# A change to a kernel

A Trainium2 kernel in Tile for eight cores. Each change is traced through the code before it is run; then its result is given, and at the end why.

## The inputs

From the reference program:

~~~python
D_MODEL = 1024
BATCH = 1
SEQ = 512
DEPTH = 2
RET_HEAD_DIM = 128
RET_WIDTH = D_MODEL // 2
RET_HEADS = RET_WIDTH // RET_HEAD_DIM
HGRN_HEAD_DIM = 128
HGRN_WIDTH = D_MODEL - RET_WIDTH
HGRN_HEADS = HGRN_WIDTH // HGRN_HEAD_DIM
MIX_WIDTH = RET_WIDTH + HGRN_WIDTH
IN_WIDTHS = [RET_WIDTH] * 4 + [HGRN_WIDTH] * 5
IN_COLS = sum(IN_WIDTHS)
RET_CHUNK = 128
HGRN_CHUNK = 64
ROPE_BASE = 10000.0
N_EXPERTS = 16
CAPACITY_FACTOR = 2
EXPERT_FF = 1024
NORM_EPS = 1e-6
kernel_name = "hymba_style_retention_hgrn2_expert_choice_encoder"
_drawn_inputs = setup_float32
def setup_float32(seed: int = 0) -> dict:
    key = jax.random.key(0)
    ks = jax.random.split(key, 14)
    f32 = jnp.float32
    x = jax.random.normal(ks[0], (BATCH, SEQ, D_MODEL), f32)
    norm1_g = 1.0 + 0.02 * jax.random.normal(ks[1], (DEPTH, D_MODEL), f32)
    w_in = jax.random.normal(ks[2], (DEPTH, D_MODEL, IN_COLS), f32) * D_MODEL ** -0.5
    ret_norm_g = 1.0 + 0.02 * jax.random.normal(ks[3], (DEPTH, RET_WIDTH), f32)
    hgrn_norm_g = 1.0 + 0.02 * jax.random.normal(ks[4], (DEPTH, HGRN_WIDTH), f32)
    w_out = jax.random.normal(ks[5], (DEPTH, MIX_WIDTH, D_MODEL), f32) * MIX_WIDTH ** -0.5
    lower_bounds = 0.1 * jax.random.normal(ks[6], (DEPTH, HGRN_WIDTH), f32)
    norm2_g = 1.0 + 0.02 * jax.random.normal(ks[7], (DEPTH, D_MODEL), f32)
    w_router = jax.random.normal(ks[8], (DEPTH, D_MODEL, N_EXPERTS), f32) * D_MODEL ** -0.5
    w_gate = jax.random.normal(ks[9], (DEPTH, N_EXPERTS, D_MODEL, EXPERT_FF), f32) * D_MODEL ** -0.5
    w_up = jax.random.normal(ks[10], (DEPTH, N_EXPERTS, D_MODEL, EXPERT_FF), f32) * D_MODEL ** -0.5
    w_down = jax.random.normal(ks[11], (DEPTH, N_EXPERTS, EXPERT_FF, D_MODEL), f32) * EXPERT_FF ** -0.5
    final_norm_g = 1.0 + 0.02 * jax.random.normal(ks[12], (D_MODEL,), f32)
    return {"x": x, "norm1_g": norm1_g, "w_in": w_in, "ret_norm_g": ret_norm_g,
            "hgrn_norm_g": hgrn_norm_g, "w_out": w_out, "lower_bounds": lower_bounds,
            "norm2_g": norm2_g, "w_router": w_router, "w_gate": w_gate, "w_up": w_up,
            "w_down": w_down, "final_norm_g": final_norm_g}
def setup_float32(seed=0):
    import zlib
    import numpy as np
    out = dict(_drawn_inputs(seed))
    spreads = {}
    factors = {'ret_norm_g': 8.966,
     'hgrn_norm_g': 8.664,
     'lower_bounds': 7.022,
     'final_norm_g': 8.324,
     'norm2_g': 4.857}
    for name, (base, spread) in spreads.items():
        noise = np.random.default_rng([zlib.crc32(name.encode()), seed]).standard_normal(out[name].shape)
        drawn = base * np.exp(spread * noise) if base else spread * noise
        out[name] = __import__('jax').numpy.asarray(drawn.astype(out[name].dtype))
    for name, factor in factors.items():
        out[name] = (out[name] * factor).astype(out[name].dtype)
    return out
def setup_inputs():
    return {k: jnp.asarray(v).astype(jnp.bfloat16) for k, v in setup_float32(0).items()}
~~~

## The kernel

This version passes the check below. Parts that the changes do not touch are left out, as marked.

~~~python
import math
import numpy as np
import ml_dtypes
from contextlib import ExitStack
from concourse import mybir
import concourse.bass as bass
BF = mybir.dt.bfloat16
F16 = mybir.dt.float16
F32 = mybir.dt.float32
AF = mybir.ActivationFunctionType
OP = mybir.AluOpType
AX = mybir.AxisListType
SYNC = mybir.DependencyInfo(mybir.DependencyClass.Sync, mybir.DependencyReason.DATA)
G8 = [list(range(8))]
ALL = ("core_a", "core_b", "hbm")
TINY = 2.0 ** -126
def input_shard_spec():
    return {
        "w_gate": (None, ALL, None, None),
        "w_up": (None, ALL, None, None),
        "w_down": (None, ALL, None, None),
    }
def core_tables():
# ... lines 24 to 26 left out
    for c in range(8):
        p, h = c // 2, c % 2
        lg = math.log1p(-(2.0 ** (-5.0 - p)))
        D = np.exp(lg * np.abs(a[:, None] - a[None, :])) * 128.0 ** -0.5
        D = D.reshape(2, 128, 256).transpose(1, 0, 2).reshape(128, 512)
# ... lines 32 to 47 left out
    return np.stack(f).astype(np.float32), np.stack(b).astype(ml_dtypes.bfloat16)
def shared_tables():
    a = np.arange(128)
    s, t = a[:, None], a[None, :]
    u = np.arange(32)[None, :]
    b16 = (s % 32) // 16 == u // 16
    masks = [b16 & (s % 32 <= u), b16 & (s % 32 >= u)]
    pair = (s % 64) == (t % 64)
    cols = np.stack([a % 64, np.full(128, 1 / 128.0), np.full(128, 1e-6)], 1)
    f = np.concatenate([pair, cols] + masks, 1).astype(np.float32)
    b = np.concatenate([s == t, np.ones((128, 64)), (s < t) * TINY], 1).astype(ml_dtypes.bfloat16)
    return f, b
def kernel(tc, ins, outs):
    nc = tc.nc
    V, A, P, T, S = nc.vector, nc.scalar, nc.gpsimd, nc.tensor, nc.sync
    pid = nc.partition_id()
    head = pid // 2
# ... lines 65 to 71 left out
    def gate(dma, after):
        if after is not None:
            tc.add_manual_dep(dma.ins, after.ins.name, SYNC, reason="dma slot")
        return dma
    with tc.sbuf_pool(name="sb", bufs=1) as sb, tc.psum_pool(name="ps", bufs=8) as pp, ExitStack() as stack:
        mp = stack.enter_context(tc.sbuf_pool(name="mix0", bufs=1))
        def ps(name="ps"):
            return pp.tile([128, 512], F32, name=name, tag="ps")
        def load_tables_set(after=None):
            if after is None:
                A.preload_act_table_set("natural_log_exp_and_others")
            else:
                with tc.issue_after(after.ins):
                    A.preload_act_table_set("natural_log_exp_and_others")
        load_tables_set()
        warmB = sb.tile([128, 512], BF, name="warmB")
        warm0 = V.memset(warmB[:], 1.0)
        def warm(n, after):
            q = ps("warm")
            for j in range(n):
                gate(T.matmul(q[:], warmB[:, 0:128], warmB[:], start=True, stop=True), after if j == 0 else None)
        xin = mp.tile([128, 2, 1024], BF, name="xin", tag="big")
        cb = sb.tile([128, 320], BF, name="cb")
        g8 = sb.tile([8, 128], BF, name="g8")
        A.dma_start(out=cb[:], in_=cb_d[:, :])
        for t in range(2):
            S.dma_start(out=xin[:, t, :], in_=ins["x"][0, bass.ds(256 * hf + 128 * t, 128), :])
        A.dma_start(out=g8[:], in_=ins["norm1_g"][0].rearrange("(k p) -> k p", p=128))
        idB, onesB, NL = cb[:, 0:128], cb[:, 128:192], cb[:, 192:320]
        WIN_ORDER = (5, 6, 4, 1, 2, 7, 0, 8, 3)
        def load_win(l, after=None, mid=None, w=None, part=(0, 9)):
            if w is None:
                w = sb.tile([128, 8, 9, 128], BF, name="win", tag="W")
            src = ins["w_in"][l].rearrange("(k p) c -> p k c", p=128)
            for j in range(*part):
                g = WIN_ORDER[j]
                o = head * 128 + g * 512
                if j == 4 and mid is not None:
                    mid()
                gate(S.dma_start(out=w[:, :, j, :], in_=src[:, :, bass.ds(o, 128)]), after)
            return w
        def load_wout(l, y, after=None):
            w = sb.tile([128, 4, 1024], BF, name="wout", tag="W") if (l, y) == (1, 0) else mp.tile([128, 4, 1024], BF, name="wout", tag=f"wout{y}")
            gate(S.dma_start(out=w[:], in_=ins["w_out"][l, 512 * y:512 * y + 512, :].rearrange("(k p) c -> p k c", p=128)), after)
            return w
        KEYS = [(u, e, f) for f in range(2) for u in range(2) for e in range(2)] + [(2, e, f) for f in range(2) for e in range(2)]
        NMS = ("w_gate", "w_up", "w_down")
        wexp = [{}, {}]
        def load_half(l, n, pool, bufs, after, part=(0, 8)):
            u, e, f = KEYS[n]
            if part[0] == 0:
                wexp[l][KEYS[n]] = pool.tile([128, 8, 512], BF, name="wexp", tag="wexp", bufs=bufs)
            ks = slice(*part)
            gate(S.dma_start(out=wexp[l][KEYS[n]][:, ks, :],
                             in_=ins[NMS[u]][l, e].rearrange("(k p) c -> p k c", p=128)[:, ks, f * 512:(f + 1) * 512]), after)
        ccf = sb.tile([128, 1286], F32, name="ccf")
        win = load_win(0, mid=lambda: S.dma_start(out=ccf[:], in_=ccf_d[bass.ds(pid, 1), :, :].rearrange("o p f -> p (o f)")))
        cs = sb.tile([128, 195], F32, name="cs")
        S.dma_start(out=cs[:], in_=cs_d[:, :])
        ccb = sb.tile([48, 386], BF, name="ccb")
        S.dma_start(out=ccb[:], in_=ccb_d[bass.ds(pid, 1), 0:48, :].rearrange("o p f -> p (o f)"))
        cosT, sinT = ccf[:, 0:256], ccf[:, 256:512]
        h1c, h0c, sgn = (ccf[:, 512 + j:513 + j] for j in range(3))
# ... lines 135 to 137 left out
        pairM = cs[:, 0:128]
        iota64, inv128, epsc = cs[:, 128:129], cs[:, 129:130], cs[:, 130:131]
        mA = cs[:, 131:195].rearrange("p (d t) -> p d t", d=2)
        selB = [ccb[:, e * 128:(e + 1) * 128] for e in range(2)]
        selS, sel2 = ccb[:, 256:384], ccb[:, 384:386]
        for n in range(3):
            load_half(0, n, sb, 9, None)
        xb = sb.tile([128, 512], BF, name="xb", tag="xb")
        for c in range(2):
            for z in range(2):
                S.dma_start(out=xb[c * 64 + z * 32:c * 64 + z * 32 + 32, :], in_=ins["x"][0, bass.ds(256 * z + 32 * pid, 32), c * 512:(c + 1) * 512])
        colb = sb.tile([128, 6], BF, name="colb")
        for l in range(2):
            for j, nm in enumerate(("ret_norm_g", "hgrn_norm_g")):
                S.dma_start(out=colb[:, 2 * l + j:2 * l + j + 1], in_=ins[nm][l, bass.ds(head * 128, 128)].rearrange("(p o) -> p o", o=1))
        wrt = sb.tile([128, 2, 8, 16], BF, name="wrt")
        wr = [wrt[:, l] for l in range(2)]
        g2t = sb.tile([128, 2, 512], BF, name="g2t")
        g2 = [g2t[:, l] for l in range(2)]
        g1t = sb.tile([128, 512], BF, name="g1t")
        gft = sb.tile([128, 512], BF, name="gft")
        def load_router():
            S.dma_start(out=wrt[:], in_=ins["w_router"].rearrange("l (k p) c -> p l k c", p=128))
            for c in range(2):
                S.dma_start(out=g2t[c * 64:(c + 1) * 64], in_=ins["norm2_g"][:, c * 512:(c + 1) * 512].partition_broadcast(64))
        def load_late(after):
            for t, src in ((g1t, ins["norm1_g"][1]), (gft, ins["final_norm_g"])):
                for c in range(2):
                    gate(S.dma_start(out=t[c * 64:(c + 1) * 64, :], in_=src[c * 512:(c + 1) * 512].partition_broadcast(64)), after)
            for l in range(2):
                gate(S.dma_start(out=colb[:, 4 + l:5 + l], in_=ins["lower_bounds"][l, bass.ds(head * 128, 128)].rearrange("(p o) -> p o", o=1)), after)
        onesF = sb.tile([128, 256], F32, name="onesF")
        P.memset(onesF[:], 1.0)
        h = sb.tile([128, 512], F32, name="h")
        junk = sb.tile([128, 512], F32, name="junk")
        colf = sb.tile([128, 6], F32, name="colf")
        idF = sb.tile([128, 128], F32, name="idF")
        idH = sb.tile([128, 128], F16, name="idH")
        lb1 = sb.tile([128, 2], F32, name="lb1")
        def rstd_of(acc_ap, n, nparts=128):
            r = sb.tile([128, 1], F32, name="rstd", tag="rstd", bufs=3)
            A.activation(r[:], acc_ap, AF.Ln, scale=1.0 / n, bias=epsc)
            A.activation(r[:], r[:], AF.Exp, scale=-0.5)
            return r
        def norm_scale():
            ss = sb.tile([128, 2], F32, name="ss", tag="ss", bufs=2)
            q = ps()
            for w in range(2):
                A.activation(junk[:, w * 256:(w + 1) * 256], h[:, w * 256:(w + 1) * 256], AF.Square, accum_out=ss[:, w:w + 1])
                T.matmul(q[:, 0:1], pairM, ss[:, w:w + 1], start=(w == 0), stop=(w == 1))
            return rstd_of(q[:, 0:1], 1024)
        HALVES = (slice(0, 256), slice(256, 512))
        def gained(gb, pool, E):
            t = pool.tile([128, 512], F32, name="hg", tag="xf")
            for sl in HALVES:
                E.tensor_tensor(t[:, sl], h[:, sl], gb[:, sl], OP.mult)
            return t
        def transposed(hl, make, dst, after=None):
            for a in range(2):
                for w, sl in enumerate(HALVES):
                    q = pp.tile([128, 2, 128], BF, name="psT", tag="ps")
# ... lines 199 to 207 left out
                if after is not None:
                    after(a)
        def exchange(*parts):
            with tc.collective(replica_groups=G8, shared_outs=[p[0] for p in parts], sems=len(parts)) as c:
                incs = [c.remote_dma_broadcast_einops(dst, src, remote_sem=sem, **kw) for sem, (dst, src, kw) in zip(c.sems, parts)]
                for sem, inc, p in zip(c.sems, incs, parts):
                    c.wait_inc(sem, inc, acquire=[p[0]])
        GATHER = dict(repeat="R p f -> S p R f")
        TO_ALL = dict(rearrange="R p S f -> S p R f")
        for l in range(2):
            if l == 1:
                mp = stack.enter_context(tc.sbuf_pool(name="mix1", bufs=1))
            QK = mp.tile([128, 2, 2, 256], F32, name="QK")
            P.memset(QK[:], 0.0)
            xa = mp.tile([128, 2, 8, 256], BF, name="xa", tag="xa")
            if l == 0:
                r4 = sb.tile([128, 2], F32, name="r4")
                gcol = sb.tile([128, 8], F32, name="gcol")
                epsc0 = sb.tile([128, 1], F32, name="epsc0")
                rowR = mp.tile([128, 256], F32, name="rowR")
                dg = mp.tile([128, 2, 128], F32, name="dg", tag="gz")
                V.memset(epsc0[:], 1e-6)
                warm(8, warm0)
                gp8 = pp.tile([128, 8], BF, name="gp8", tag="ps")
                T.transpose(gp8[:], g8[:], idB[0:8, 0:8])
                V.tensor_copy(gcol[:], gp8[:])
                for t in range(2):
                    q = pp.tile([128, 8, 128], BF, name="psT", tag="ps")
                    for k in range(8):
                        T.transpose(q[:, k, :], xin[:, t, k * 128:(k + 1) * 128], idB)
                    sqj = mp.tile([128, 1024], BF, name="sqj", tag="xA")
                    A.activation(sqj[:], xin[:, t, :], AF.Square, accum_out=r4[:, t:t + 1])
                    xg32 = mp.tile([128, 8, 128], F32, name="xg32", tag=("exs", "post")[t])
# ... lines 241 to 251 left out
            else:
                allT = mp.tile([128, 2, 8, 8, 32], BF, name="allT", tag="allT")
                hl = mp.tile([128, 2, 512], BF, name="hl", tag="xL", bufs=2)
                xT = mp.tile([128, 2, 4, 2, 8, 32], BF, name="xT", tag="big")
                hg = gained(g1t, mp, V)
                r1 = norm_scale()
                xf = mp.tile([128, 512], F32, name="xf", tag="em")
                def make(a, sl):
                    if a == 0:
                        if sl.start == 0:
                            V.tensor_scalar(hl[:, 0, sl], hg[:, sl], r1[:], None, OP.mult)
                        else:
                            A.activation(hl[:, 0, sl], hg[:, sl], AF.Copy, scale=r1[:])
                            V.tensor_scalar(xf[:], hg[:], r1[:], None, OP.mult)
                    else:
                        V.tensor_tensor(hl[:, 1, sl], xf[:, sl], hl[:, 0, sl], OP.subtract)
                def copies(a):
                    x1 = xT[:, a, 0].rearrange("p z k i -> p (z k i)")
                    A.activation(xT[:, a, 1].rearrange("p z k i -> p (z k i)"), x1, AF.Copy)
                    V.tensor_copy(xT[:, a, 2:4].rearrange("p q z k i -> p q (z k i)"), x1.unsqueeze(1).to_broadcast([128, 2, 512]))
                transposed(hl, make, lambda a, j: xT[:, a, 0, :, j:8:4, :].rearrange("p z c i -> p c z i"), copies)
                exchange(*[(allT[:, a].rearrange("p r k i -> p r (k i)"), xT[:, a].rearrange("p q z k i -> p (q z) (k i)"), TO_ALL)
                           for a in range(2)])
                for a in range(2):
                    for s in range(2):
                        src = allT[:, a, 4 * s:4 * s + 4, :, :].rearrange("p r k i -> p k r i")
                        dst = xa[:, a, :, s * 128:(s + 1) * 128].rearrange("p k (r i) -> p k r i", r=4)
                        if a == 0:
                            got = P.tensor_copy(dst, src)
                        else:
                            A.activation(dst, src, AF.Copy)
                for n in range(6):
                    load_half(1, n, sb, 9, got)
                warm(6, added)
                with tc.issue_after(got.ins):
                    P.tensor_copy(colf[:, 4:6], colb[:, 4:6])
                lbm = sb.tile([128, 1], F32, name="lbm")
                lbf = colf[:, 4:6]
                V.tensor_tensor(lbm[:], lbf[:, 0:1], lbf[:, 1:2], OP.max)
                V.tensor_scalar(lbf, lbf, lbm[:], None, OP.subtract)
                A.activation(lbf, lbf, AF.Exp)
                V.tensor_tensor(lbm[:], lbf[:, 0:1], lbf[:, 1:2], OP.add)
# ... lines 294 to 296 left out
            if l == 0:
                V.tensor_copy(idH[:], idB)
            def proj(ps_ap, g, t0, t1):
                n = 0
                for a in range(2):
                    for k in range(8):
                        rhs = xa[:, a, k, :] if l == 0 else allT[:, a, :, k, :]
                        T.matmul(ps_ap, win[:, k, g, :], rhs, start=(n == 0), stop=(n == 15))
                        n += 1
# ... lines 306 to 308 left out
            if l == 0:
# ... lines 310 to 313 left out
                rope_tab = mp.tile([128, 2, 256], F32, name="ropet", tag="xL0")
# ... lines 315 to 319 left out
            def normed(ps_ap, n, nm, tag):
                if l == 1:
                    return ps_ap
                t = mp.tile([128, 256 * n], F32, name=nm, tag=tag)
                V.tensor_tensor(t[:].rearrange("p (n t) -> p n t", n=n), ps_ap.rearrange("p (n t) -> p n t", n=n),
                                rowR[:].unsqueeze(1).to_broadcast([128, n, 256]), OP.mult)
                return t[:]
# ... lines 327 to 329 left out
            zz = mp.tile([128, 3, 768], F32, name="zz", tag="big")
# ... lines 331 to 333 left out
            q2 = mp.tile([128, 256], F32, name="q2", tag="q2")
            def sigmoid_chain(src, sl):
                V.tensor_scalar(z[:, sl], src, -40.0, None, OP.max)
                A.activation(ez[:, sl], z[:, sl], AF.Exp, scale=-1.0)
                A.activation(sg[:, sl], ez[:, sl], AF.Ln, bias=1.0)
# ... lines 339 to 349 left out
            pf = mp.tile([128, 2, 257], F32, name="pf", tag="pf")
# ... lines 351 to 356 left out
            xE = mp.tile([128, 2, 256], F32, name="xE", tag="xE")
            kE = mp.tile([128, 256], F32, name="kE", tag="kE")
            b2 = mp.tile([128, 2], F32, name="b2", tag="b2")
# ... lines 360 to 363 left out
            def rope(dst, src):
                t2 = mp.tile([128, 256], F32, name="t2", tag="t2")
                V.tensor_tensor(t2[0:64, :], src[64:128, :], sinr[64:128, :], OP.mult)
                V.tensor_tensor(t2[64:128, :], src[0:64, :], sinr[0:64, :], OP.mult)
                V.tensor_tensor(dst, src, cosr, OP.mult)
                V.tensor_tensor(dst, dst, t2[:], OP.add)
            kT = mp.tile([128, 256], F32, name="kT", tag="kT")
# ... lines 371 to 376 left out
            for s in range(2):
# ... lines 378 to 384 left out
                v = mp.tile([128, 256], F32, name=f"v{s}", tag=f"v{s}")
# ... lines 386 to 390 left out
            exs = mp.tile([128, 11, 256], F32, name="exs", tag="exs")
# ... lines 392 to 403 left out
            gz = mp.tile([128, 512], F32, name="gz", tag="gz")
            ge = mp.tile([128, 512], F32, name="ge", tag="ge")
            def silu_gate(y):
                sl = slice(256 * y, 256 * y + 256)
                V.tensor_scalar(gz[:, sl], normed(gp[:, sl], 1, "gn", "zq"), -80.0, None, OP.max)
                A.activation(ge[:, sl], gz[:, sl], AF.Exp, scale=-1.0)
                A.activation(ge[:, sl], ge[:, sl], AF.Ln, bias=1.0)
                A.activation(ge[:, sl], ge[:, sl], AF.Exp, scale=-1.0)
                gate(P.tensor_tensor(gz[:, sl], gz[:, sl], ge[:, sl], OP.mult), got_so if y == 1 else None)
            proj(gp[:, 0:256], 7, 0, 256)
            stp = ps("stp")
            for y in range(2):
                for s in range(2):
                    T.matmul(stp[:, y * 128:(y + 1) * 128], kx[:, y * 256 + s * 128:y * 256 + (s + 1) * 128],
                             vt[s][:, y * 128:(y + 1) * 128], start=(s == 0), stop=(s == 1))
            stated = A.activation(sst, stp[:, 0:256], AF.Copy)
            if l == 0:
                load_half(0, 3, sb, 9, stated, (0, 4))
            exchange((sall, sst, GATHER))
            so = mp.tile([128, 256], F32, name="so", tag="t2")
            qT = mp.tile([128, 256], F32, name="qT", tag="qT")
            rope(qT[:], qg[:, 0:256])
            qW = mp.tile([128, 256], F32, name="qW", tag="qW")
            P.tensor_tensor(qW[:], qT[:], wrow, OP.mult)
            xA = mp.tile([128, 2, 256], F32, name="xA", tag="xA")
            x2f = xA[:].rearrange("p d t -> p (d t)")
            V.tensor_tensor(xA[:].rearrange("p d (b u) -> p d b u", u=16),
                            tv.rearrange("p d (b u) -> p d b u", u=16),
                            pf[:, 0:2, 8:257:16].unsqueeze(3).to_broadcast([128, 2, 16, 16]), OP.subtract)
            V.tensor_scalar(x2f, x2f, -42.0, 42.0, OP.max, OP.min)
            ep = mp.tile([128, 2, 256], F32, name="ep", tag="ep")
            em = mp.tile([128, 2, 256], F32, name="em", tag="em")
# ... lines 436 to 448 left out
            S_ = ps("S_")
            for li, L in enumerate((16, 32, 64, 128)):
# ... lines 451 to 453 left out
                x = mp.tile([128, 2, 256], F32, name="xL", tag="xL", bufs=2)
# ... lines 455 to 459 left out
                else:
                    nm = mp.tile([128, 2], F32, name="nm", tag="nm")
# ... lines 462 to 467 left out
                else:
                    qkL = mp.tile([128, 2, 2, 256], F32, name="qkL", tag="qkL", bufs=2)
# ... lines 470 to 478 left out
                if li == 0:
                    for b in range(2):
                        for d in range(2):
                            for g in range(4):
                                c0 = b * 128 + 32 * g
                                T.matmul(S_[32 * g:32 * g + 32, b * 256 + c0:b * 256 + c0 + 32], kt[:, d, c0:c0 + 32], qt[:, d, c0:c0 + 32],
                                         start=(d == 0), stop=(d == 1))
                else:
                    for s0 in range(0, 256, 2 * L):
                        for d in range(2):
                            k0, q0 = s0 + d * L, s0 + (1 - d) * L
                            b = k0 // 128
                            T.matmul(S_[k0 - 128 * b:k0 - 128 * b + L, b * 256 + q0:b * 256 + q0 + L], kt[:, d, k0:k0 + L], qt[:, d, q0:q0 + L],
                                     start=True, stop=True)
            P.tensor_tensor(xE[:, 0, :], xE[:, 0, :], q2[:], OP.mult)
            post = mp.tile([128, 2176], F32, name="post", tag="post")
            sh = post[:, 0:512].rearrange("p (s t) -> p s t", s=2)
            sr = post[:, 512:1024].rearrange("p (s t) -> p s t", s=2)
            m1 = post[:, 1024:1152].rearrange("p (b d t) -> p b d t", d=2, b=2)
            sq = post[:, 1152:1664]
            mx = post[:, 1664:2176].rearrange("p (y t) -> p y t", y=2)
            if l == 0:
                A.activation(colf[:, 0:4], colb[:, 0:4], AF.Copy)
            rp = ps("rp")
            for s in range(2):
                T.matmul(rp[:, s * 256:(s + 1) * 256], kT[:, s * 128:(s + 1) * 128], qT[:], start=True, stop=True)
            V.tensor_tensor(sr, rp[:].rearrange("p (s t) -> p s t", s=2), Dret, OP.mult)
            got_so = P.tensor_copy(so[:], sall[:, bass.ds(2 * head + 1 - hf, 1), :].rearrange("p o f -> p (o f)"))
            V.tensor_tensor(m1, bA[:, 0:128].rearrange("p (b d t) -> p b d t", d=2, b=2),
                            mA.unsqueeze(1).to_broadcast([128, 2, 2, 32]), OP.mult)
            V.tensor_tensor(m1[:, :, 0, :], m1[:, :, 0, :], m1[:, :, 1, :], OP.add)
            for s in range(2):
                A.activation(sh[:, s, :], S_[:, s * 256:(s + 1) * 256], AF.Copy)
            dgn = post[:, 0:768].rearrange("p (b x) -> p b x", b=2)
            for g in range(4):
                rows = slice(32 * g, 32 * g + 32)
                V.tensor_tensor(dgn[rows, :, 32 * g:32 * g + 32], dgn[rows, :, 32 * g:32 * g + 32], m1[rows, :, 0, :], OP.add)
            silu_gate(0)
            proj(gp[:, 256:512], 8, 0, 256)
            if l == 0:
                load_router()
            wout = [load_wout(l, y, stated) for y in (1, 0)][::-1]
            silu_gate(1)
            gain_r, gain_h = colf[:, 2 * l:2 * l + 1], colf[:, 2 * l + 1:2 * l + 2]
            ro = ps("ro")
            for s in range(2):
                T.matmul(ro[:, 0:256], vt[s][:, 0:128], sr[:, s, :], start=(s == 0), stop=False)
            T.matmul(ro[:, 0:256], so[:, 0:128], qW[:], start=False, stop=True)
            ho = ps("ho")
            for s in range(2):
                T.matmul(ho[:, 0:256], vt[s][:, 128:256], sh[:, s, :], start=(s == 0), stop=False)
            A.activation(sq[:, 0:256], ro[:, 0:256], AF.Square)
            msq = ps("msq")
            T.matmul(msq[:, 0:256], onesF[:, 0:128], sq[:, 0:256], start=True, stop=True)
            T.matmul(ho[:, 0:256], so[:, 128:256], xE[:, 0, :], start=False, stop=True)
            rr = mp.tile([128, 256], F32, name="rr", tag="em")
            A.activation(rr[:], msq[:, 0:256], AF.Ln, scale=1.0 / 128, bias=epsc)
            A.activation(rr[:], rr[:], AF.Exp, scale=-0.5)
            V.scalar_tensor_tensor(mx[:, 0, :], ro[:, 0:256], gain_r, gz[:, 256:512], OP.mult, OP.mult)
            A.activation(sq[:, 256:512], ho[:, 0:256], AF.Square)
            msh = ps("msh")
            T.matmul(msh[:, 0:256], onesF[:, 0:128], sq[:, 256:512], start=True, stop=True)
            V.tensor_tensor(mx[:, 0, :], mx[:, 0, :], rr[:], OP.mult)
            V.scalar_tensor_tensor(mx[:, 1, :], ho[:, 0:256], gain_h, gz[:, 0:256], OP.mult, OP.mult)
            exb = mp.tile([128, 2304], F32, name="exb", tag="big")
            ab32, rb32 = exb[:, 0:768].rearrange("p (r f) -> p r f", r=8), exb[:, 768:1536].rearrange("p (r f) -> p r f", r=8)
            ab, rb = ab32.bitcast(BF), rb32.bitcast(BF)
            mr = exb[:, 1536:2048].bitcast(BF).rearrange("p (q m z i) -> p q m z i", q=4, m=4, z=2)
            mrs = exb[:, 2048:2304].rearrange("p (r i) -> p r i", r=8)
            A.activation(ab32[:, :, 64:96], msh[:, 0:256].rearrange("p (r i) -> p r i", r=8), AF.Copy)
            for y in (0, 1):
                mq = mx[:, y, :].rearrange("p (r i) -> p r i", r=8)
                hi = ab[:, :, 64 * y:64 * y + 32]
                A.activation(hi, mq, AF.Copy)
                if y == 0:
                    warm(16, None)
                packed = V.tensor_tensor(ab[:, :, 64 * y + 32:64 * y + 64], mq, hi, OP.subtract)
            exchange((rb32, ab32, TO_ALL))
            rv = rb[:, :, 0:128].rearrange("p (q z) (m i) -> p z q m i", z=2, m=4)
            mixed = V.tensor_copy(mr[:, :, :, 0, :], rv[:, 0])
            A.activation(mr[:, :, :, 1, :], rv[:, 1], AF.Copy)
            P.tensor_copy(mrs, rb32[:, :, 64:96])
            op = [ps("op0"), ps("op1")]
            for y in (1, 0):
                n = 0
                for q4 in range(4):
                    for a in range(2):
                        for c in range(2):
                            T.matmul(op[y][c * 64:(c + 1) * 64, :], mr[:, q4, 2 * y + a, :, :].rearrange("p z i -> p (z i)"),
                                     wout[y][:, q4, c * 512:(c + 1) * 512], start=(n == 0), stop=(n == 7))
                        n += 1
                if y == 1:
                    sp = ps("sp")
                    for c in range(2):
                        for q4 in range(4):
                            T.matmul(sp[c * 64:(c + 1) * 64, 0:1], mrs[:, 2 * q4:2 * q4 + 2, :].rearrange("p z i -> p (z i)"), inv128,
                                     start=(q4 == 0), stop=(q4 == 3))
                    rh = rstd_of(sp[:, 0:1], 512)
                    V.scalar_tensor_tensor(h[:], op[1][:], rh[:], (xb if l == 0 else h)[:], OP.mult, OP.add)
            V.tensor_tensor(h[:], h[:], op[0][:], OP.add)
            if l == 0:
                load_half(0, 3, sb, 9, mixed, (4, 8))
            for n in range(4, 7) if l == 0 else range(6, 9):
                load_half(l, n, sb, 9, mixed)
            stack.pop_all().close()
            with tc.sbuf_pool(name=f"moe{l}", bufs=1) as mo:
                hl2 = mo.tile([128, 2, 512], BF, name="hl2", tag="hl")
                xT2 = mo.tile([128, 2, 8, 64], BF, name="xT2", tag="xT")
                x16 = mo.tile([128, 512], F16, name="x16", tag="x16")
                xh = gained(g2[l], mo, P)
                def make2(a, sl):
                    if a == 0:
                        V.tensor_tensor(hl2[:, 0, sl], h[:, sl], g2[l][:, sl], OP.mult)
                    else:
                        V.tensor_tensor(hl2[:, 1, sl], xh[:, sl], hl2[:, 0, sl], OP.subtract)
                transposed(hl2, make2, lambda a, j: xT2[:, a, j:8:4, :].rearrange("p c (z i) -> p c z i", z=2))
                r2 = norm_scale()
                V.tensor_scalar(x16[:], xh[:], r2[:], None, OP.mult)
                xg = mo.tile([128, 8, 512], F16, name="xg", tag="xg")
# ... lines 598 to 603 left out
                af = mo.tile([64, 16], F32, name="af", tag="af")
                a3 = mo.tile([64, 3, 16], BF, name="a3", tag="a3")
                am = mo.tile([64, 2], F32, name="am", tag="am")
                top = V.reduce_max(am[:, 0:1], lg[0:64, 0:16], AX.X, negate=True)
                warm(5, top)
                V.tensor_scalar(am[:, 0:1], am[:, 0:1], r2[0:64, :], None, OP.mult)
                A.activation(af[:], lg[0:64, 0:16], AF.Exp, bias=am[:, 0:1], scale=r2[0:64, :], accum_out=am[:, 1:2])
                V.reciprocal(am[:, 1:2], am[:, 1:2])
                V.tensor_scalar(a3[:, 0, :], af[:], am[:, 1:2], None, OP.mult)
                V.scalar_tensor_tensor(af[:], af[:], am[:, 1:2], a3[:, 0, :], OP.mult, OP.subtract)
                V.tensor_copy(a3[:, 1, :], af[:])
                V.tensor_tensor(a3[:, 2, :], af[:], a3[:, 1, :], OP.subtract)
                afp = pp.tile([48, 64], BF, name="afp", tag="ps")
                T.transpose(afp[:], a3[:].rearrange("p a e -> p (a e)"), idB[0:64, 0:64])
                warm(3, None)
                aTm = mo.tile([48, 64], BF, name="aTm", tag="aTm")
                V.tensor_copy(aTm[:], afp[:])
                aT = mo.tile([48, 8, 64], BF, name="aT", tag="aT")
                exchange((aT[:], aTm[:], GATHER), (xg[:], x16[:], GATHER))
                aN = mo.tile([48, 512], BF, name="aN", tag="aN")
                seen = V.tensor_copy(aN[:].rearrange("p (z r i) -> p z r i", z=2, r=8), aT[:].rearrange("p r (z i) -> p z r i", z=2))
                if l == 0:
                    for n in range(7, 9):
                        load_half(l, n, sb, 9, seen)
                for n in range(9, 12):
                    load_half(l, n, mo, 3, seen)
                if l == 0:
                    load_late(seen)
                    win = load_win(1, seen, part=(0, 7))
                aR = aN[:]
                cp = ps("cp")
                for j in range(4):
                    T.matmul(cp[:, 2 * j:2 * j + 2], aN[:, 128 * j:128 * j + 128], sel2, start=True, stop=True)
                ac = mo.tile([128, 8], F32, name="ac", tag="ac")
                V.tensor_copy(ac[:], cp[:, 0:8])
                arp, arS = [], []
                for e in range(2):
                    ar = ps("ar")
                    T.matmul(ar[:], selB[e], aR, start=True, stop=True)
                    a_s = mo.tile([128, 512], F32, name="arS", tag="arS", bufs=2)
                    A.activation(a_s[:], ar[:], AF.Copy)
                    arp.append(ar)
                    arS.append(a_s)
                aes = ps("aes")
                T.matmul(aes[:], selS, aR, start=True, stop=True)
                rk = ps("rk")
                for j in range(4):
                    cms = []
                    for e in range(2):
                        cm = mo.tile([128, 512], BF, name="cm", tag="cm", bufs=6)
# ... lines 654 to 656 left out
                        R = P if (e, j) in ((0, 3), (1, 3), (1, 0)) else V
# ... lines 658 to 666 left out
                PT = mo.tile([128, 512], BF, name="PT", tag="PT")
                warm(2, cmp_)
                V.tensor_scalar(PT[:], rk[:], iota64, None, OP.is_equal)
                pd = [pp.tile([128, 4, 128], BF, name="pd", tag="ps") for _ in range(2)]
                PTd = mo.tile([128, 8, 2, 64], BF, name="PTd", tag="hl")
# ... lines 672 to 677 left out
                Pm = mo.tile([128, 8, 128], BF, name="Pm", tag="xf")
                A.activation(Pm[:, 0:4, :], pd[0][:], AF.Copy)
                V.tensor_copy(Pm[:, 4:8, :], pd[1][:])
                gt = mo.tile([128, 1], F32, name="gt", tag="gt")
                xe = mo.tile([128, 8, 128], F16, name="xe", tag="xe")
# ... lines 683 to 691 left out
                hid = mo.tile([128, 1024], F16, name="hid", tag="hid")
                hT = mo.tile([128, 8, 128], F16, name="hT", tag="hT")
                def gate_up(f, between=None):
                    gu = [ps("gpx"), ps("upx")]
                    for u in range(2):
                        if u == 1 and between is not None:
                            between()
                        for k in range(8):
                            for e in range(2):
                                T.matmul(gu[u][e * 64:(e + 1) * 64, :], xe[:, k, e * 64:(e + 1) * 64],
                                         wexp[l][u, e, f][:, k, :], start=(k == 0), stop=(k == 7))
                    s_ = A.activation(junk[:], gu[0][:], AF.Silu)
                    V.tensor_tensor(hid[:, f * 512:(f + 1) * 512], junk[:], gu[1][:], OP.mult)
                    return s_
                def turn(f):
                    hp = pp.tile([128, 4, 128], F16, name="hp", tag="ps")
                    for k in range(4):
                        T.transpose(hp[:, k, :], hid[:, (4 * f + k) * 128:(4 * f + k + 1) * 128], idH[:])
                    V.tensor_copy(hT[:, 4 * f:4 * f + 4, :], hp[:])
                yp = [ps("yp0"), ps("yp1")]
                def down(f, k0):
                    for k in range(k0, k0 + 4):
                        for e in range(2):
                            T.matmul(yp[f][e * 64:(e + 1) * 64, :], hT[:, k, e * 64:(e + 1) * 64],
                                     wexp[l][2, e, f][:, k, :], start=(k == 0), stop=(k == 7))
                gate_up(0)
                silu = gate_up(1, lambda: turn(0))
                down(0, 0)
                turn(1)
                down(1, 0)
                down(0, 4)
                down(1, 4)
                load_tables_set(silu)
                ydt = F16
                na = 1
                yh = mo.tile([128, na, 1024], F16, name="yh", tag="yh")
                ys = [mo.tile([128, 8, 256], ydt, name="ys", tag=tg) for tg in ("xg", "ys")]
                yr = mo.tile([128, 2, 8, 256], ydt, name="yr", tag="yr")
                for f in range(2):
                    sl = slice(f * 512, (f + 1) * 512)
                    if f == 0:
                        V.tensor_scalar(yh[:, 0, sl], yp[f][:], gt[:], None, OP.mult)
                    else:
                        A.activation(yh[:, 0, sl], yp[f][:], AF.Copy, scale=gt[:])
                for w in range(2):
                    for r2 in range(4):
                        yq = ps("yq")
                        for u in range(2):
                            r = 2 * r2 + u
                            for c in range(2):
                                T.matmul(yq[c * 64:(c + 1) * 64, u * 256:(u + 1) * 256], PTd[:, r, 0, :],
                                         yh[:, 0, c * 512 + w * 256:c * 512 + (w + 1) * 256], start=True, stop=True)
                        dst = ys[w][:, 2 * r2:2 * r2 + 2, :].rearrange("p r f -> p (r f)")
                        if r2 % 2 == 0:
                            A.activation(dst, yq[:], AF.Copy)
                        else:
                            V.tensor_copy(dst, yq[:])
                warm(8, None)
                exchange(*[(yr[:, w], ys[w][:], TO_ALL) for w in range(2)])
                for w in range(2):
                    hw = h[:, w * 256:(w + 1) * 256]
                    yt = ps("yt")
                    for r in range(8):
                        T.matmul(yt[:, 0:256], idH[:], yr[:, w, r, :], start=(r == 0), stop=(r == 7))
                    added = V.tensor_tensor(hw, hw, yt[:, 0:256], OP.add)
                    if l == 0 and w == 0:
                        load_win(1, added, w=win, part=(7, 9))
        hg = gained(gft, sb, V)
        rf = norm_scale()
        fo = sb.tile([128, 2, 256], BF, name="fo", tag="xb")
        fa = sb.tile([128, 2, 8, 256], BF, name="fa", tag="W")
        for w, sl in enumerate(HALVES):
            V.tensor_scalar(fo[:, w, :], hg[:, sl], rf[:], None, OP.mult)
        exchange(*[(fa[:, w], fo[:, w], GATHER) for w in range(2)])
        ov = outs[0][0].rearrange("(z r i) (c w f) -> w c z i r f", z=2, r=8, c=2, w=2)
        for w in range(2):
            for c in range(2):
                for z in range(2):
                    (S if z == 0 else A).dma_start(out=ov[w, c, z], in_=fa[c * 64 + z * 32:c * 64 + z * 32 + 32, w])
~~~

## The check

Each version is built for the chip and then run in the instruction-level simulator with its race detector on. The run must end, and the outputs must be finite and agree with the reference within bounds. A version can fail by a data race, a semaphore race, a deadlock, NaN or inf, wrong values, a read of memory that it has not written, or a refusal by the build. The simulator fills memory that was never written with NaN and refuses most reads of bytes that still belong to an earlier tile. Tile gives a tile its slot at its first write; tiles of one tag take their slots in the order in which the code first writes them, while other ready work may be reordered; a deadlock over slots is found when the kernel is built.

## Change 1, to the kernel above

~~~diff
--- before.py
+++ after.py
@@ -143,23 +143,24 @@
         for n in range(3):
             load_half(0, n, sb, 9, None)
         xb = sb.tile([128, 512], BF, name="xb", tag="xb")
-        for c in range(2):
-            for z in range(2):
-                S.dma_start(out=xb[c * 64 + z * 32:c * 64 + z * 32 + 32, :], in_=ins["x"][0, bass.ds(256 * z + 32 * pid, 32), c * 512:(c + 1) * 512])
         colb = sb.tile([128, 6], BF, name="colb")
-        for l in range(2):
-            for j, nm in enumerate(("ret_norm_g", "hgrn_norm_g")):
-                S.dma_start(out=colb[:, 2 * l + j:2 * l + j + 1], in_=ins[nm][l, bass.ds(head * 128, 128)].rearrange("(p o) -> p o", o=1))
+        def load_small(after):
+            for l in range(2):
+                for j, nm in enumerate(("ret_norm_g", "hgrn_norm_g")):
+                    gate(S.dma_start(out=colb[:, 2 * l + j:2 * l + j + 1], in_=ins[nm][l, bass.ds(head * 128, 128)].rearrange("(p o) -> p o", o=1)), after)
+            for c in range(2):
+                for z in range(2):
+                    gate(S.dma_start(out=xb[c * 64 + z * 32:c * 64 + z * 32 + 32, :], in_=ins["x"][0, bass.ds(256 * z + 32 * pid, 32), c * 512:(c + 1) * 512]), after)
         wrt = sb.tile([128, 2, 8, 16], BF, name="wrt")
         wr = [wrt[:, l] for l in range(2)]
         g2t = sb.tile([128, 2, 512], BF, name="g2t")
         g2 = [g2t[:, l] for l in range(2)]
         g1t = sb.tile([128, 512], BF, name="g1t")
         gft = sb.tile([128, 512], BF, name="gft")
-        def load_router():
-            S.dma_start(out=wrt[:], in_=ins["w_router"].rearrange("l (k p) c -> p l k c", p=128))
+        def load_router(after):
             for c in range(2):
-                S.dma_start(out=g2t[c * 64:(c + 1) * 64], in_=ins["norm2_g"][:, c * 512:(c + 1) * 512].partition_broadcast(64))
+                gate(S.dma_start(out=g2t[c * 64:(c + 1) * 64], in_=ins["norm2_g"][:, c * 512:(c + 1) * 512].partition_broadcast(64)), after)
+            gate(S.dma_start(out=wrt[:], in_=ins["w_router"].rearrange("l (k p) c -> p l k c", p=128)), after)
         def load_late(after):
             for t, src in ((g1t, ins["norm1_g"][1]), (gft, ins["final_norm_g"])):
                 for c in range(2):
@@ -280,7 +281,9 @@
                             got = P.tensor_copy(dst, src)
                         else:
                             A.activation(dst, src, AF.Copy)
-                for n in range(6):
+                load_win(1, got, w=win, part=(7, 9))
+                wout1 = load_wout(1, 1, got)
+                for n in range(3):
                     load_half(1, n, sb, 9, got)
                 warm(6, added)
                 with tc.issue_after(got.ins):
@@ -417,8 +420,6 @@
                     T.matmul(stp[:, y * 128:(y + 1) * 128], kx[:, y * 256 + s * 128:y * 256 + (s + 1) * 128],
                              vt[s][:, y * 128:(y + 1) * 128], start=(s == 0), stop=(s == 1))
             stated = A.activation(sst, stp[:, 0:256], AF.Copy)
-            if l == 0:
-                load_half(0, 3, sb, 9, stated, (0, 4))
             exchange((sall, sst, GATHER))
             so = mp.tile([128, 256], F32, name="so", tag="t2")
             qT = mp.tile([128, 256], F32, name="qT", tag="qT")
@@ -491,12 +492,10 @@
                             T.matmul(S_[k0 - 128 * b:k0 - 128 * b + L, b * 256 + q0:b * 256 + q0 + L], kt[:, d, k0:k0 + L], qt[:, d, q0:q0 + L],
                                      start=True, stop=True)
             P.tensor_tensor(xE[:, 0, :], xE[:, 0, :], q2[:], OP.mult)
-            post = mp.tile([128, 2176], F32, name="post", tag="post")
+            post = mp.tile([128, 1152], F32, name="post", tag="post")
             sh = post[:, 0:512].rearrange("p (s t) -> p s t", s=2)
             sr = post[:, 512:1024].rearrange("p (s t) -> p s t", s=2)
             m1 = post[:, 1024:1152].rearrange("p (b d t) -> p b d t", d=2, b=2)
-            sq = post[:, 1152:1664]
-            mx = post[:, 1664:2176].rearrange("p (y t) -> p y t", y=2)
             if l == 0:
                 A.activation(colf[:, 0:4], colb[:, 0:4], AF.Copy)
             rp = ps("rp")
@@ -516,8 +515,11 @@
             silu_gate(0)
             proj(gp[:, 256:512], 8, 0, 256)
             if l == 0:
-                load_router()
-            wout = [load_wout(l, y, stated) for y in (1, 0)][::-1]
+                load_small(stated)
+                wout = [load_wout(0, y, stated) for y in (1, 0)][::-1]
+            else:
+                load_half(1, 3, sb, 9, stated)
+                wout = [load_wout(1, 0, stated), wout1]
             silu_gate(1)
             gain_r, gain_h = colf[:, 2 * l:2 * l + 1], colf[:, 2 * l + 1:2 * l + 2]
             ro = ps("ro")
@@ -527,42 +529,39 @@
             ho = ps("ho")
             for s in range(2):
                 T.matmul(ho[:, 0:256], vt[s][:, 128:256], sh[:, s, :], start=(s == 0), stop=False)
-            A.activation(sq[:, 0:256], ro[:, 0:256], AF.Square)
+            exb = mp.tile([128, 3072], F32, name="exb", tag="big")
+            ab, rb = exb[:, 0:1024].rearrange("p (r f) -> p r f", r=8), exb[:, 1024:2048].rearrange("p (r f) -> p r f", r=8)
+            mr = exb[:, 2048:2560].bitcast(BF).rearrange("p (q m z i) -> p q m z i", q=4, m=4, z=2)
+            mrs = exb[:, 2560:2816].rearrange("p (r i) -> p r i", r=8)
+            mt = exb[:, 2816:3072].rearrange("p (r i) -> p r i", r=8)
+            def owned(ap):
+                return ap.rearrange("p (r i) -> p r i", r=8)
+            T.matmul(ho[:, 0:256], so[:, 128:256], xE[:, 0, :], start=False, stop=True)
+            warm(14, None)
+            A.activation(ab[:, :, 64:96], owned(ro[:, 0:256]), AF.Square)
+            V.scalar_tensor_tensor(ab[:, :, 0:32], owned(ro[:, 0:256]), gain_r, owned(gz[:, 256:512]), OP.mult, OP.mult)
+            A.activation(ab[:, :, 96:128], owned(ho[:, 0:256]), AF.Square)
+            packed = V.scalar_tensor_tensor(ab[:, :, 32:64], owned(ho[:, 0:256]), gain_h, owned(gz[:, 0:256]), OP.mult, OP.mult)
+            exchange((rb, ab, TO_ALL))
+            def split(src, y):
+                mh = mr[:, :, 2 * y, :, :]
+                sv = src.rearrange("p (q z) i -> p q z i", z=2)
+                A.activation(mh, sv, AF.Copy)
+                return V.tensor_tensor(mr[:, :, 2 * y + 1, :, :], sv, mh, OP.subtract)
             msq = ps("msq")
-            T.matmul(msq[:, 0:256], onesF[:, 0:128], sq[:, 0:256], start=True, stop=True)
-            T.matmul(ho[:, 0:256], so[:, 128:256], xE[:, 0, :], start=False, stop=True)
+            T.matmul(msq[:, 0:256], onesF[:, 0:128], rb[:, :, 64:96], start=True, stop=True)
+            P.tensor_copy(mrs, rb[:, :, 96:128])
+            mixed = split(rb[:, :, 32:64], 1)
             rr = mp.tile([128, 256], F32, name="rr", tag="em")
             A.activation(rr[:], msq[:, 0:256], AF.Ln, scale=1.0 / 128, bias=epsc)
             A.activation(rr[:], rr[:], AF.Exp, scale=-0.5)
-            V.scalar_tensor_tensor(mx[:, 0, :], ro[:, 0:256], gain_r, gz[:, 256:512], OP.mult, OP.mult)
-            A.activation(sq[:, 256:512], ho[:, 0:256], AF.Square)
-            msh = ps("msh")
-            T.matmul(msh[:, 0:256], onesF[:, 0:128], sq[:, 256:512], start=True, stop=True)
-            V.tensor_tensor(mx[:, 0, :], mx[:, 0, :], rr[:], OP.mult)
-            V.scalar_tensor_tensor(mx[:, 1, :], ho[:, 0:256], gain_h, gz[:, 0:256], OP.mult, OP.mult)
-            exb = mp.tile([128, 2304], F32, name="exb", tag="big")
-            ab32, rb32 = exb[:, 0:768].rearrange("p (r f) -> p r f", r=8), exb[:, 768:1536].rearrange("p (r f) -> p r f", r=8)
-            ab, rb = ab32.bitcast(BF), rb32.bitcast(BF)
-            mr = exb[:, 1536:2048].bitcast(BF).rearrange("p (q m z i) -> p q m z i", q=4, m=4, z=2)
-            mrs = exb[:, 2048:2304].rearrange("p (r i) -> p r i", r=8)
-            A.activation(ab32[:, :, 64:96], msh[:, 0:256].rearrange("p (r i) -> p r i", r=8), AF.Copy)
-            for y in (0, 1):
-                mq = mx[:, y, :].rearrange("p (r i) -> p r i", r=8)
-                hi = ab[:, :, 64 * y:64 * y + 32]
-                A.activation(hi, mq, AF.Copy)
-                if y == 0:
-                    warm(16, None)
-                packed = V.tensor_tensor(ab[:, :, 64 * y + 32:64 * y + 64], mq, hi, OP.subtract)
-            exchange((rb32, ab32, TO_ALL))
-            rv = rb[:, :, 0:128].rearrange("p (q z) (m i) -> p z q m i", z=2, m=4)
-            mixed = V.tensor_copy(mr[:, :, :, 0, :], rv[:, 0])
-            A.activation(mr[:, :, :, 1, :], rv[:, 1], AF.Copy)
-            P.tensor_copy(mrs, rb32[:, :, 64:96])
+            V.tensor_tensor(mt, rb[:, :, 0:32], owned(rr[:]), OP.mult)
+            split(mt, 0)
             op = [ps("op0"), ps("op1")]
             for y in (1, 0):
                 n = 0
-                for q4 in range(4):
-                    for a in range(2):
+                for a in range(2):
+                    for q4 in range(4):
                         for c in range(2):
                             T.matmul(op[y][c * 64:(c + 1) * 64, :], mr[:, q4, 2 * y + a, :, :].rearrange("p z i -> p (z i)"),
                                      wout[y][:, q4, c * 512:(c + 1) * 512], start=(n == 0), stop=(n == 7))
@@ -571,14 +570,14 @@
                     sp = ps("sp")
                     for c in range(2):
                         for q4 in range(4):
-                            T.matmul(sp[c * 64:(c + 1) * 64, 0:1], mrs[:, 2 * q4:2 * q4 + 2, :].rearrange("p z i -> p (z i)"), inv128,
+                            T.matmul(sp[c * 64:(c + 1) * 64, 0:1], mrs[:, 2 * q4:2 * q4 + 2, :].rearrange("p z i -> p (z i)"), onesF[:, 0:1],
                                      start=(q4 == 0), stop=(q4 == 3))
                     rh = rstd_of(sp[:, 0:1], 512)
                     V.scalar_tensor_tensor(h[:], op[1][:], rh[:], (xb if l == 0 else h)[:], OP.mult, OP.add)
             V.tensor_tensor(h[:], h[:], op[0][:], OP.add)
             if l == 0:
-                load_half(0, 3, sb, 9, mixed, (4, 8))
-            for n in range(4, 7) if l == 0 else range(6, 9):
+                load_router(mixed)
+            for n in range(3, 6) if l == 0 else range(4, 7):
                 load_half(l, n, sb, 9, mixed)
             stack.pop_all().close()
             with tc.sbuf_pool(name=f"moe{l}", bufs=1) as mo:
@@ -622,14 +621,13 @@
                 exchange((aT[:], aTm[:], GATHER), (xg[:], x16[:], GATHER))
                 aN = mo.tile([48, 512], BF, name="aN", tag="aN")
                 seen = V.tensor_copy(aN[:].rearrange("p (z r i) -> p z r i", z=2, r=8), aT[:].rearrange("p r (z i) -> p z r i", z=2))
-                if l == 0:
-                    for n in range(7, 9):
-                        load_half(l, n, sb, 9, seen)
+                for n in range(6 if l == 0 else 7, 9):
+                    load_half(l, n, sb, 9, seen)
                 for n in range(9, 12):
                     load_half(l, n, mo, 3, seen)
                 if l == 0:
                     load_late(seen)
-                    win = load_win(1, seen, part=(0, 7))
+                    win = load_win(1, seen, part=(0, 4))
                 aR = aN[:]
                 cp = ps("cp")
                 for j in range(4):
@@ -718,8 +716,8 @@
                 silu = gate_up(1, lambda: turn(0))
                 down(0, 0)
                 turn(1)
+                down(0, 4)
                 down(1, 0)
-                down(0, 4)
                 down(1, 4)
                 load_tables_set(silu)
                 ydt = F16
@@ -755,7 +753,7 @@
                         T.matmul(yt[:, 0:256], idH[:], yr[:, w, r, :], start=(r == 0), stop=(r == 7))
                     added = V.tensor_tensor(hw, hw, yt[:, 0:256], OP.add)
                     if l == 0 and w == 0:
-                        load_win(1, added, w=win, part=(7, 9))
+                        load_win(1, added, w=win, part=(4, 7))
         hg = gained(gft, sb, V)
         rf = norm_scale()
         fo = sb.tile([128, 2, 256], BF, name="fo", tag="xb")
~~~

### Trace

1. The diff in order.
 - Loads: the bare DMAs into `xb` and `colb[:, 0:4]` become `load_small(after)`. `load_router` takes a gate and loads `g2t` before `wrt`.
 - Layer 1 start: `load_win(1, got, w=win, part=(7, 9))`, `wout1` (tag `wout1`), then halves 0 to 2 (tag `wexp`, 9 slots).
 - State: the half load `load_half(0, 3, ..., (0, 4))` goes.
 - `post`: 2176 to 1152 columns; `sq` and `mx` go.
 - After `proj(gp[:, 256:512], 8, ...)`: `load_small(stated)` and two `wout` in layer 0; half 3 and `wout` in layer 1.
 - Mix tail: `exb` has 3072 columns. Squares and gained values go raw through the exchange, and the gained values are split on the receiver; `msq` is formed there. `op` matmul order changes, and `sp` uses `onesF`.
 - `load_router(mixed)`, halves 3 to 5 or 4 to 6; at `seen`, halves 6 to 8 or 7 to 8; `win` parts (0,4) and (4,7).
 - `down(0, 4)` now comes before `down(1, 0)`.

2. Who writes `colb` before its first read? After the change, the writers of columns 0 to 3 are only the four DMAs in `load_small`, and `load_late` writes columns 4 and 5. The call `load_small(stated)` stands after `silu_gate(0)` and `proj(gp[:, 256:512], 8, 0, 256)`. The reader is an unchanged line, `if l == 0: A.activation(colf[:, 0:4], colb[:, 0:4], AF.Copy)`, just after `m1` is defined and before `rp = ps("rp")`. That reader comes earlier in the code than the call.

3. Could the dependency tracking still put the DMA first? Dependencies follow the order in which instructions are traced. The read of `colb[:, 0:4]` is traced with no earlier writer, so it has no read-after-write edge; the later DMA gets a write-after-read edge and must follow it. The gate on `stated` only delays the DMA further. In layer 0, `load_late(seen)` is later still. Before the change the four DMAs stood in the preamble, so the read had its writers. Now `colb` has not been written, and has no slot from a write, when the copy reads it. This is certain on every schedule and on every core.

4. What would follow downstream? `gain_r` and `gain_h` are `colf` columns, used as scalars in both `scalar_tensor_tensor` instructions that fill `ab[:, :, 0:32]` and `ab[:, :, 32:64]`. Unwritten bytes hold NaN, so NaN would reach `op`, `h` and the outputs if the read itself were not stopped. The copy is not repeated in layer 1, so columns 0 to 3 of `colf` are never refreshed.

5. `xb` moves by the same function. Its reader is `(xb if l == 0 else h)[:]` after `op[1]`, behind the call, so it is written first. `g2t` and `wrt` are loaded at `load_router(mixed)`, before `gained(g2[l], mo, P)`. Both close.

6. Expert halves. Layer 0: 0 to 2 early, 3 to 5 at `mixed`, 6 to 8 at `seen`, 9 to 11 in `mo`, which makes twelve keys. Layer 1: 0 to 2 at `got`, 3 at `stated`, 4 to 6 at `mixed`, 7 and 8 at `seen`, 9 to 11 in `mo`. Each key is created once with `part[0] == 0`. Nine from `sb` meet nine slots, and layer 1 reuses slots whose readers, the layer 0 expert matmuls, come earlier in the code. Closed.

7. `win` of layer 1: groups j 0 to 3 at `seen`, 4 to 6 at `added`, 7 and 8 at `got`. The printed late users are `proj(gp[:, 0:256], 7, ...)` and `proj(..., 8, ...)`, traced after `got`. The `W` slot then goes to `wout` (1,0), whose load is traced after the last printed `proj`. Closed as far as printed.

8. Space. `exb` is 12288 bytes, and tag `big` earlier peaked at 9216 (`zz` and the old `exb`): plus 3072. `post` falls from 8704 to 4608, above the 4096 of `xg32` under the same tag: minus 4096. The net change is a reduction.

9. Mix tail shapes. `ab` is [128, 8, 128] and columns 0:32, 32:64, 64:96 and 96:128 are all filled before the exchange. `exb` ends at 2816 + 256 = 3072. `rb[:, :, 64:96]` supplies 8 × 32 = 256 moving columns into `msq[:, 0:256]`, within one bank. Each VectorE instruction there has one PSUM tensor, `ro` or `ho`, with `gz` in SBUF; the Trainium skill's PSUM page allows one. `P.tensor_copy(mrs, rb[...])` is SBUF to SBUF, legal for GpSimd.

10. Arithmetic of the tail. Formerly `msh` repeated the partition sum on 128 rows and `inv128` undid it. Now raw squares are summed once with a column of ones, which gives the same value before `rstd_of(sp, 512)`. `rr` is indexed by (r i) on the receiver, matching `rb[:, :, 0:32]`. `split` writes m = 2y and 2y + 1, matching `mr[:, q4, 2 * y + a]`. With a outside q4, n still runs from 0 to 7. Closed.

11. `down(0, 4)` reads `hT` blocks 4 to 7 after `turn(1)` wrote them, and `yp[0]` and `yp[1]` are separate PSUM tiles. Closed. `core_tables` and `transposed` are partly left out, but neither call could write `colb` from the printed interface.

12. Forecast: the one fault found is the layer 0 copy into `colf`, which reads `colb[:, 0:4]` before any instruction has written it. It is met on every schedule, ahead of the NaN that it would spread. The builder might refuse a tile without a slot or find a cycle there, but the fault itself is a read of unwritten memory.

Verdict before the run: it reads memory that it has not written, or goes out of bounds (chance of passing: 3 in 100).

### Result

The version read memory that it had not written, or went out of bounds.

~~~text
concourse.bass_interp.WorkerFailure: Worker process crashed during simulation: 1 (exit code 1), 2 (exit code 1), 3 (exit code 1), 4 (exit code 1), 5 (exit code 1), 6 (exit code 1), 7 (exit code 1), 8 (exit code 1)
Worker 1 raised RuntimeError: Attempt to read data for sbuf tensor colb_143 (id: 18) accessed memory that's uninitialized
(The other workers' errors are in this exception's `raised`, and on stderr.)
~~~

## Trying a fix

Steps 2 and 3 found this: `colb_143` is `colb`, unwritten when the layer 0 copy into `colf` reads it, here on workers 1 to 8. The copy must follow `load_small(stated)`; moved there, it leaves the change's DMA order alone and still precedes `gain_r` and `gain_h`.

~~~diff
--- before.py
+++ after.py
@@ -497,6 +497,4 @@
             sr = post[:, 512:1024].rearrange("p (s t) -> p s t", s=2)
             m1 = post[:, 1024:1152].rearrange("p (b d t) -> p b d t", d=2, b=2)
-            if l == 0:
-                A.activation(colf[:, 0:4], colb[:, 0:4], AF.Copy)
             rp = ps("rp")
             for s in range(2):
@@ -517,4 +515,5 @@
             if l == 0:
                 load_small(stated)
+                A.activation(colf[:, 0:4], colb[:, 0:4], AF.Copy)
                 wout = [load_wout(0, y, stated) for y in (1, 0)][::-1]
             else:
~~~

The copy now has the four DMAs as earlier writers, so it waits for them, and both gain reads follow it. The only gate on the DMAs is `stated`, which is an earlier ScalarE instruction, so no cycle arises. No tile or byte is added. The remaining risk is a second fault in the rewritten exchange tail or the moved weight loads, which the early stop hid; steps 5 to 11 found none. Chance of passing: 85 in 100.

The patched version passed the check.

The pass confirms the moved copy: it now has its four DMAs as writers. The patched version was not run on a chip. The fault is cured, and the change keeps its deferred loads. The try's "here on workers 1 to 8" is wider than the printed message: all eight workers crashed, but only worker 1's error is shown. That the others stopped at the same read is inferred, since the order of the copy and the DMAs in the code does not depend on the core.

## Why change 1 failed

The deciding rule: most reads of uninitialized memory are refused, as the message shows for this copy's read of `colb`. Tile's edges follow the order in which accesses are traced, so a load traced later can only be ordered behind the read. Before the change, the preamble DMAs protected the copy.

A chip would be harmed too (not run): the gains would be whatever SBUF held, and `colf[:, 0:4]` is copied only in layer 0, so both layers would use them.

The trace in hindsight. The forecast was right, by the right cause, and steps 2 and 3 decided it. The result settles the doubt in step 12: the build neither refused the tile nor found a cycle, and the simulator stopped at the read. Step 4's NaN was not reached. The patched version's pass showed no second fault behind the first, in line with steps 5 to 11.

Step 8 holds in "above the 4096 of `xg32` under the same tag": `xg32` is [128, 8, 128] in F32, 4096 bytes, and tag `post` holds the larger 4608; "`zz` and the old `exb`" are 9216 each, also right. Step 9 is too wide in "Each VectorE instruction there has one PSUM tensor, `ro` or `ho`": that fits the two that fill `ab`, while the product into `mt` and the subtraction in `split` read no PSUM tensor, so its conclusion on the limit stands.

Steps 7 and 11 leaned on left-out lines and said so.

To carry over. When a load is moved into a function that is called later, find every reader that needs the loaded data and check that the call precedes each in code order; a gate on the load cannot help a read that is traced before it.
